# A change to a kernel

A Trainium2 kernel in raw Bass. Each change is traced through the code before it is run; then its result is given, and at the end why.

## The inputs

From the reference program:

~~~python
D_MODEL = 1024
BATCH = 1
SEQ = 1024
DEPTH = 1
DN_HEADS = 8
DN_HEAD_DIM = 64
DN_WIDTH = DN_HEADS * DN_HEAD_DIM
DN_CONV = 3
DN_CHUNK = 64
ATT_GROUPS = ((128, 1), (512, 4), (2048, 16))
N_GROUPS = 3
ATT_HEADS_PER_GROUP = 8
ATT_HEAD_DIM = 64
ATT_HEADS = N_GROUPS * ATT_HEADS_PER_GROUP
ATT_WIDTH = ATT_HEADS * ATT_HEAD_DIM
ATT_OUT_WIDTH = ATT_HEADS_PER_GROUP * ATT_HEAD_DIM
ATT_BLOCK = 64
ALIBI_MAX = 8.0
D_FF = 2816
FFN_CONV = 3
IN_PROJ_SIZES = (3 * DN_WIDTH, DN_WIDTH, 2 * DN_HEADS, 2 * DN_HEADS,
                 ATT_WIDTH, ATT_WIDTH, ATT_WIDTH, D_MODEL, D_MODEL)
D_IN_PROJ = 3 * DN_WIDTH + DN_WIDTH + 4 * DN_HEADS + 3 * ATT_WIDTH + 2 * D_MODEL
EPS = 1e-6
NEG_INF = -1e30
PLE_DIM = 256
NORM_EPS = 1e-6
S5_WIDTH = 512
S5_GROUP = 16
S5_GROUPS = S5_WIDTH // S5_GROUP
S5_STATE = 64
S5_DT_MIN = 1e-3
S5_DT_MAX = 1e-1
LRU_WIDTH = 1280
LRU_HEADS = 10
LRU_HEAD_DIM = LRU_WIDTH // LRU_HEADS
LRU_C = 8.0
CONV_WIDTH = 4
_drawn_inputs = setup_inputs
def setup_inputs(seed=0):
    out = dict(first_inputs(seed))
    for name, value in second_inputs(seed + 1).items():
        if name != "x":
            out[name + "_2"] = value
    return out
def setup_inputs(seed=0):
    import zlib
    import numpy as np
    out = dict(_drawn_inputs(seed))
    spreads = {}
    factors = {'attn_q_norm_w': 8.0,
     'attn_k_norm_w': 8.0,
     's5_a_re_2': 200.0,
     'lru_b_a_2': 50.268,
     'lru_b_x_2': 30.011,
     's5_a_im_2': 36.632,
     's5_log_dt_2': 39.192,
     's5_b_re_2': 49.44,
     's5_b_im_2': 50.256,
     's5_c_re_2': 50.496,
     's5_c_im_2': 49.784}
    for name, (base, spread) in spreads.items():
        noise = np.random.default_rng([zlib.crc32(name.encode()), seed]).standard_normal(out[name].shape)
        drawn = base * np.exp(spread * noise) if base else spread * noise
        out[name] = __import__('jax').numpy.asarray(drawn.astype(out[name].dtype))
    for name, factor in factors.items():
        out[name] = (out[name] * factor).astype(out[name].dtype)
    return out
~~~

## The kernel

This version passes the check below. Parts that the changes do not touch are left out, as marked.

~~~python
from contextlib import ExitStack
import numpy as np
import concourse.bass as bass
from concourse import mybir
F32 = mybir.dt.float32
F32R = mybir.dt.float32r
ALU = mybir.AluOpType
ACT = mybir.ActivationFunctionType
AXX = mybir.AxisListType.X
ds = bass.ds
P = 128
T = 1024
H = T // 2
# ... lines 14 to 19 left out
NT = 8
FT = 22
KB = 1024
DENSE = [
# ... lines 24 to 26 left out
    ("attnout", 4, [4, 4]),
# ... lines 28 to 68 left out
def last_block(name):
    n = 0
    for other, count, tiles in DENSE:
        n += count * len(tiles)
        if other == name:
            return n
# ... lines 75 to 126 left out
def program(nc, a, out):
    with ExitStack() as ctx:
# ... lines 129 to 131 left out
        def once(name):
            first.append(nc.alloc_semaphore(name))
            return first[-1]
        slab = ctx.enter_context(nc.sbuf_tensor("slab", [P, 207 * KB // 4], F32))
        base = nc.lookup_mloc(slab).addr
        def at(name, kb, shape, dt=F32):
            assert kb * KB + int(np.prod(shape[1:])) * 4 <= 207 * KB, name
            return nc.alloc_sbuf_tensor_at(name, shape, dt, offset=base + int(kb * KB))
# ... lines 140 to 155 left out
        IDENT, ONES, BLK = con("ident"), con("ones"), con("blk")
        DP = [ctx.enter_context(nc.psum_tensor(f"DP{i}", [P, T], F32)) for i in range(2)]
        B45 = ctx.enter_context(nc.psum_tensor("B45", [P, T], F32))
        B67 = ctx.enter_context(nc.psum_tensor("B67", [P, T], F32))
# ... lines 160 to 162 left out
        mm_done = sem("mm_done")
# ... lines 164 to 211 left out
        def product(pe, b, hi, lo, tiles=None, within=None):
            pe.wait_ge(w_split, b.n + 1)
            pe.wait_ge(psum_free[b.slot], b.loads - 1)
            for k in range(b.kt):
# ... lines 216 to 219 left out
                for w, x, one, end in ((WH, hi, k == 0, False), (WH, lo, False, False),
                                       (WL, hi, False, k == b.kt - 1)):
                    for half in range(2):
                        mm = pe.matmul(DP[b.slot][:, half * H:half * H + H], w[b.slot][:, k, :],
                                       x[:, k, half * H:half * H + H], start=one, stop=end)
            mm.then_inc(mm_done, 1)
        part_ready = sem("part_ready")
        part_read = sem("part_read")
        def product_into(pe, b, dst, k0, kt, hi, lo):
            for k in range(kt):
                for w, x, one, end in ((WH, hi, k == 0, False), (WH, lo, False, False),
                                       (WL, hi, False, k == kt - 1)):
                    for half in range(2):
                        mm = pe.matmul(dst[:, half * H:half * H + H], w[b.slot][:, k0 + k, :],
                                       x[:, k, half * H:half * H + H], start=one, stop=end)
            return mm
# ... lines 236 to 253 left out
        SQ = [at(f"SQ{i}", S0 + 4 * i, [P, T]) for i in range(2)]
# ... lines 255 to 273 left out
        def norm_pe(pe, c):
            for k in range(KD):
                pe.wait_ge(sq_ready, c.nt + k + 1)
                for half in range(2):
                    mm = pe.matmul(B67[:, half * H:half * H + H], ONES, SQ[k % 2][:, half * H:half * H + H],
                                   start=(k == 0), stop=(k == KD - 1))
                mm.then_inc(sq_used, 1)
# ... lines 281 to 300 left out
        VZ = at("VZ", S0 + 16, [P, 10, 2, P])
        SS = [at(f"SS{i}", S0 + 26 + 2 * i, [P, 2, 256]) for i in range(2)]
        PP = [at(f"PP{i}", S0 + 30 + 2 * i, [P, 2, 256]) for i in range(2)]
        PTS = [at(f"PTS{i}", S0 + 34 + 2 * i, [P, 4, P]) for i in range(2)]
# ... lines 305 to 310 left out
        BANK = [x[:, i * H:i * H + H] for x in (DP[0], DP[1], B45, B67) for i in range(2)]
        SPS, PTP, PVP, SUMS = BANK[4:6], BANK[6], BANK[7][:, 0:P], BANK[7][:, 256:256 + 4 * NT]
        bias_in = once("bias_in")
        rkb_ready, qa_ready, kraw_ready, vr_ready, asq_ready, sums_done, art_ready, rkt_ready, spread_ready, kz_done = (
            once(n) for n in ("rkb_ready", "qa_ready", "kraw_ready", "vr_ready", "asq_ready", "sums_done", "art_ready",
                              "rkt_ready", "spread_ready", "kz_done"))
        vt_ready, vn_ready, sb_ready = once("vt_ready"), once("vn_ready"), once("sb_ready")
        s_ready, s_read, mx_ready, nm_ready, p_ready, pt_ready, pt_evac, pv_ready, pv_evac = (once(n) for n in (
# ... lines 319 to 350 left out
        SEL = at("SEL", S0 + 44, [8, NPAIR, P])
# ... lines 352 to 354 left out
        sel_in = once("sel_in")
        st_t, st_evac, st_step, st_sub, st_exp, st_w = (once(n) for n in (
            "st_t", "st_evac", "st_step", "st_sub", "st_exp", "st_w"))
        wb_ready, wb_used, og_sum, gb_done = (once(n) for n in (
# ... lines 359 to 361 left out
        PAIRS = [B45, B67]
        def attn_pe(pe):
# ... lines 364 to 384 left out
            def values(i, t):
# ... lines 386 to 394 left out
                for h in range(2):
                    for c, (v, _) in enumerate(chunks):
                        n = h * len(chunks) + c
                        mm = pe.matmul(PVP, VZ[:, v, h, :], PTS[t % 2][:, n, :], start=(n == 0),
                                       stop=(n == 2 * len(chunks) - 1))
                mm.then_inc(pv_ready, 1)
# ... lines 401 to 405 left out
            def square_sums(i, pos):
# ... lines 407 to 410 left out
                for t in range(NT):
                    o = 16 * pos + 2 * t
                    sq = ASQ[:, P * t:P * t + P] if pos else att_tokens(i % NG, t)(ASQ[:, :])
                    mm = pe.matmul(SUMS[:, o:o + 2], sq, BLK[:, 0:P:64], start=True, stop=True)
                mm.then_inc(sums_done, 1)
# ... lines 416 to 458 left out
            def spread_w(n):
# ... lines 460 to 466 left out
                for half in range(2):
                    mm = pe.matmul(PAIRS[n % 2][:, half * H:half * H + H], SEL[:, p, :],
                                   STM[g][:, half * H:half * H + H], start=True, stop=True)
                mm.then_inc(wb_ready, 1)
# ... lines 471 to 484 left out
        def attn_act(act):
# ... lines 486 to 511 left out
            def spread_v(i):
# ... lines 513 to 516 left out
                for h in range(2):
                    o = slice(64 * h, 64 * h + 64)
# ... lines 519 to 534 left out
            def take_k(i):
# ... lines 536 to 539 left out
                for h in range(2):
                    r = slice(64 * h, 64 * h + 64)
# ... lines 542 to 611 left out
        def attn_dve(dve):
# ... lines 613 to 647 left out
            def scale_k(i):
                b = att_block(i, 1)
                dve.wait_ge(spread_ready, i + 1)
                for h in range(2):
                    r = slice(64 * h, 64 * h + 64)
# ... lines 653 to 722 left out
                        pool_sums(pool, p)
        def pool_sums(pool, p):
            for g in (1, 2):
                pool.wait_ge(wb_used, NG * p + g + 1)
                if g == 2:
                    pool.wait_ge(og_sum, 2 * p + 1)
                pool.tensor_tensor(OG[0][:, p, :], OG[0][:, p, :], OG[g][:, p, :], ALU.add).then_inc(og_sum, 1)
        SG = [at(f"SG{i}", S0 + 4 * i, [P, T]) for i in range(2)]
        sg_ready, sg_used, mx_done = sem("sg_ready"), sem("sg_used"), sem("mx_done")
        def mix_pe(pe, name):
            with pe.Fori(0, 8) as m:
                product(pe, Block(name, m, 0), XH, XL)
                product(pe, Block(name, m, 1), YH, YL)
        def mix_act(act, name, done):
            with act.Fori(0, 8) as m:
                b = Block(name, m, 0)
                act.wait_ge(mm_done, b.n + 1)
                act.wait_ge(sg_used, m + done)
                act.activation(SG[0][:, :], DP[b.slot][:, :], ACT.Sigmoid).then_inc(sg_ready, 1)
                act.wait_ge(sg_ready, m + (done + 1))
                act.sem_inc(psum_free[b.slot], 1)
        def mix_dve(dve, name, done, add, first):
            with dve.Fori(0, 8) as m:
                b = Block(name, m, 1)
                dve.wait_ge(mm_done, b.n + 1)
                dve.wait_ge(sg_ready, m + (done + 1))
                o = MX[:, ds(m, 1), :].rearrange("p a n -> p (a n)")
                if add:
                    dve.tensor_tensor(SG[1][:, :], SG[0][:, :], DP[b.slot][:, :], ALU.mult).then_inc(sg_used, 1)
                    dve.wait_ge(sg_used, m + (done + 1))
                    dve.tensor_tensor(o, o, SG[1][:, :], ALU.add).then_inc(mx_done, 1)
                else:
                    dve.tensor_tensor(o, SG[0][:, :], DP[b.slot][:, :], ALU.mult).then_inc(sg_used, 1)
                    dve.wait_ge(sg_used, m + (done + 1))
# ... lines 757 to 763 stand in the diff
        XX = [[at(f"XX{v}{e}", 120 + 4 * v + 2 * e, [P, 2, 2, P]) for e in range(2)] for v in range(2)]
        YY = [[at(f"YY{v}{e}", S0 + 38 + 4 * v + 2 * e, [P, 2, 2, P]) for e in range(2)] for v in range(2)]
        CM, SB = at("CM", S0, [P, 6, 2, 64]), at("SB", S0 + 3, [P, 2, P])
        CUM, ABN = at("CUM", S0 + 4, [P, 5, 2, NT, 8]), at("ABN", S0 + 6.5, [P, NT, 48])
        RB = [at(f"RB{e}", S0 + 8 + 2 * e, [P, 2, 2, P]) for e in range(2)]
        PM = [at(f"PM{e}", S0 + 12 + e, [P, 2, 2, 64]) for e in range(2)]
        TMP, V1, V2, OQ = (at(n, S0 + 14 + i, [P, 2, 2, 64]) for i, n in enumerate(("TMP", "V1", "V2", "OQ")))
        KN = at("KN", S0 + 18, [P, NT, P])
        VB = at("VB", S0 + 22, [P, 2, NT, P])
        OD, OSQ = at("OD", S0 + 30, [P, NT, P]), at("OSQ", S0 + 34, [P, NT, P])
        PSC = at("PSC", S0 + 46, [P, 3, 2, NT, 2])
        RK = [at(f"RK{i}", S0 + 46.375 + 0.125 * i, [P, 2, NT, 2]) for i in range(2)]
        EGT = at("EGT", S0 + 46.625, [P, 2 * NT, NPAIR])
        SS16 = at("SS16", S0 + 46.875, [P, 2 * NT])
        VT, CVT = at("VT", 116, [P, T]), at("CVT", 124, [P, T])
        DSQ = at("DSQ", S0 + 38, [P, T])
        mx_dram = nc.dram_tensor("mx_dram", [P, KD, T], F32, kind="Internal").ap()
        AB = at("AB", 96, [48, T])
        AB1, AB2 = at("AB1", 100, [16, T]), at("AB2", 104, [16, T])
        NEA = at("NEA", 108, [16, 1])
        PT_X, PT_U, PT_E = BANK[0:2], BANK[2:4], BANK[4:6]
        PT_V, PT_S = BANK[6], BANK[7]
        cm_in, mx_out = once("cm_in"), once("mx_out")
        mx_in = [once(f"mx_in{i}") for i in range(4)]
        ab_set, ab_act, ab_dve, abt, abn_ready, cum_ps, cum_act, cum_dve = (once(n) for n in (
# ... lines 789 to 796 stand in the diff
        lp_ready, lpm_ready, lxt_ready, lx_ready, lu_ready, ly_ready = ([once(f"{n}{e}") for e in range(2)] for n in (
            "lp_ready", "lpm_ready", "lxt_ready", "lx_ready", "lu_ready", "ly_ready"))
        ks_ready, qs_ready, tmp_ready, oq_ready, v_ps, v1_ready, v2_ready, ds_ready, qkv_ready, st_ready, oqs_ready, \
            o_done = (once(n) for n in ("ks_ready", "qs_ready", "tmp_ready", "oq_ready", "v_ps", "v1_ready", "v2_ready",
                                        "ds_ready", "qkv_ready", "st_ready", "oqs_ready", "o_done"))
        o_sq, o_red, o_w, o_root, o_scale, o_norm, o_turned, oa_done = (once(n) for n in (
            "o_sq", "o_red", "o_w", "o_root", "o_scale", "o_norm", "o_turned", "oa_done"))
        NL = 6
        NGRP = NPAIR * NT
        def grp(n):
            return n // NT, n % NT, n % 2, n // 2 % 2
        def chunk(s, d):
            return 7 - s if d else s
        def toks(s, d):
            return slice(P * chunk(s, d), P * chunk(s, d) + P)
        def updates(n):
            return n // NT * 7 + n % NT
        def twice(v):
            return v.rearrange("p (a k) -> p a k", a=1).broadcast_to([P, 2, P])
        def part(x, l, t):
            return x.rearrange("p (m t b) -> p t m b", t=2, b=2 << l)[:, t]
        def halves(y, l):
            b = 2 << l
# ... lines 820 to 825 stand in the diff
            sp.wait_ge(gb_done, m + 1)
            sp.dma_start(mx_dram[:, m, :], GB[m][:, :]).then_inc(mx_out, 16)
        def mx_fill(sp):
            sp.wait_ge(mx_out, 128)
            sp.wait_ge(qkv_ready, NGRP - 2)
            sp.dma_start(MX[:, 0:2, :], mx_dram[:, 0:2, :]).then_inc(mx_in[0], 16)
            for e in range(2):
                sp.wait_ge(lu_ready[e], 16 * NL)
            sp.dma_start(MX[:, 4:6, :], mx_dram[:, 4:6, :]).then_inc(mx_in[2], 16)
            sp.dma_start(MX[:, 6:8, :], mx_dram[:, 6:8, :]).then_inc(mx_in[3], 16)
            sp.wait_ge(qkv_ready, NGRP)
            sp.dma_start(MX[:, 2:4, :], mx_dram[:, 2:4, :]).then_inc(mx_in[1], 16)
        def out_block(m):
            return Block("attnout", m // 2, m % 2)
        def attnout_pe(pe):
            def ab_turn(k):
                if k == 2:
                    pe.wait_ge(ab_act, 5)
                    pe.wait_ge(ab_dve, 2)
                    for c in range(NT):
                        tr = pe.transpose(B45[:, 48 * c:48 * c + 48], AB[:, P * c:P * c + P], IDENT[0:48, 0:48])
                    tr.then_inc(abt, 1)
            def cum_sums(k):
                if k == 2:
                    pe.wait_ge(abn_ready, 1)
                    for kind in range(2):
                        for d in range(2):
                            o = H + (2 * kind + d) * 64
                            mm = pe.matmul(B45[:, o:o + 64].rearrange("p (c h) -> p c h", h=8),
                                           con("ones") if kind else con("tri", d, P), ABN[:, :, 8 * d:8 * d + 8],
                                           start=True, stop=True)
                    mm.then_inc(cum_ps, 1)
            for m in range(8):
                product(pe, out_block(m), YHB, YL, None if m else lambda k: ((yh_ready, k + 1), (yl_ready, k + 1)),
                        within={3: ab_turn, 5: cum_sums}.get(m))
# ... lines 861 to 871 left out
        def attnout_dve(dve):
            dve.wait_ge(og_sum, 2 * NPAIR)
            dve.memset(AB[:, :], 0.0).then_inc(ab_set, 1)
            for m in range(8):
# ... lines 876 to 886 left out
                if m == 5:
# ... lines 888 to 894 left out
                    for h in range(2):
                        r = slice(64 * h, 64 * h + 64)
                        dve.tensor_copy(EGT[r, :, :], CUM[r, 3].rearrange("p d c (q h) -> p h (d c) q", h=2)[:, h]
                                        ).then_inc(cum_dve, 1)
        def delta_pe(pe):
            def scan1(n):
# ... lines 901 to 903 left out
                else:
                    pe.wait_ge(st_zero, p + 1)
                    pe.wait_ge(vb_ready, p + 1)
                for d in range(2):
                    mm = pe.matmul(PT_S[:, P * d:P * d + P], KQ[:, 0, toks(s, d)], SB[:, d, :], start=True, stop=True)
                mm.then_inc(ks_ready, 1)
                if n:
                    pe.wait_ge(o_done, n)
                for d in range(2):
                    mm = pe.matmul(PT_V[:, P * d:P * d + P], KQ[:, 1, toks(s, d)], SB[:, d, :], start=True, stop=True)
                mm.then_inc(qs_ready, 1)
            def scan2(n):
                p, s, e, v = grp(n)
                pe.wait_ge(ly_ready[e], NL * (n // 2 + 1))
                pe.wait_ge(tmp_ready, n + 1)
                pe.wait_ge(oq_ready, n + 1)
                for d in range(2):
                    for h in range(2):
                        o = 256 + P * d + 64 * h
                        mm = pe.matmul(PT_V[:, o:o + 64], YY[v][e][:, d, h, :], TMP[:, d, h, :], start=True, stop=True)
                mm.then_inc(v_ps, 1)
            def scan3(n):
                p, s, e, v = grp(n)
                if s < 7:
                    pe.wait_ge(v2_ready, updates(n) + 1)
                    for d in range(2):
                        mm = pe.matmul(PT_S[:, 256 + P * d:256 + P * d + P], KN[:, chunk(s, d), :],
                                       V2[:, d].rearrange("p h n -> p (h n)"), start=True, stop=True)
                    mm.then_inc(ds_ready, 1)
                pe.wait_ge(v1_ready, n + 1)
                for d in range(2):
                    for h in range(2):
                        o = P * d + 64 * h
                        mm = pe.matmul(PT_V[:, o:o + 64], DQ[v][e][:, d, h, 1, :], V1[:, d, h, :], start=True, stop=True)
                mm.then_inc(qkv_ready, 1)
            def spread_g(n):
                p, s, e, v = grp(n)
                pe.wait_ge(rb_ready, n + 1)
                if n >= 2:
                    pe.wait_ge(y0_ready, n - 1)
                else:
                    pe.wait_ge(cum_dve, 4)
                for d in range(2):
                    mm = pe.matmul(PT_E[e][:, 256 * d:256 * d + 256], ONES, RB[e][:, d].rearrange("p h n -> p (h n)"),
                                   start=True, stop=True)
                mm.then_inc(r_ready, 1)
# ... lines 950 to 968 stand in the diff
                        tr = pe.transpose(PT_E[e][:, o:o + P], DQ[v][e][:, d, h, 0, :], IDENT)
                tr.then_inc(a_turned, 1)
            def turn_x0(n):
                p, s, e, v = grp(n)
                pe.wait_ge(x0_ready, n + 1)
                for d in range(2):
                    for h in range(2):
                        o = P * (2 * d + h)
                        tr = pe.transpose(PT_E[e][:, o:o + P], XX[v][e][:, d, h, :], IDENT)
                tr.then_inc(x_turned, 1)
            def times_a(n, l):
                p, s, e, v = grp(n)
                if l == 0:
                    pe.wait_ge(y0_ready, n + 1)
                if n // 2 * NL + l:
                    pe.wait_ge(ly_ready[e], n // 2 * NL + l)
                for d in range(2):
                    for h in range(2):
                        o = 64 * (2 * d + h)
                        mm = pe.matmul(PT_U[e][:, o:o + 64].rearrange("p (m b) -> p m b", b=2 << l),
                                       AA[v][e][:, d, h, :], part(YY[v][e][:, d, h, :], l, 1 - d), start=True, stop=True)
                mm.then_inc(lp_ready[e], 1)
            def turn_y(n, l):
                p, s, e, v = grp(n)
                if n // 2 * 5 + l > 1:
                    pe.wait_ge(lx_ready[e], n // 2 * 5 + l - 1)
                for d in range(2):
                    for h in range(2):
                        o = P * (2 * d + h)
                        tr = pe.transpose(PT_X[e][:, o:o + P], YY[v][e][:, d, h, :], IDENT)
                tr.then_inc(lxt_ready[e], 1)
            def times_x(n, l):
                p, s, e, v = grp(n)
                pe.wait_ge(lpm_ready[e], n // 2 * NL + l + 1)
                if l:
                    pe.wait_ge(lx_ready[e], n // 2 * 5 + l)
                for d in range(2):
                    for h in range(2):
                        o = 256 + 64 * (2 * d + h)
                        mm = pe.matmul(PT_U[e][:, o:o + 64], XX[v][e][:, d, h, :], PM[e][:, d, h, :],
                                       start=True, stop=True)
                mm.then_inc(lu_ready[e], 1)
# ... lines 1011 to 1017 left out
            def square_sums(p, i):
                pe.wait_ge(dsq_ready, 2 * p + i + 1)
                pe.wait_ge(kn_ready, p + 1)
                if i:
                    pe.wait_ge(rt_ready, 2 * p + 1)
                for c in range(NT):
                    o = 16 * i + 2 * c
                    mm = pe.matmul(PT_S[:, o:o + 2], DSQ[:, P * c:P * c + P], BLK[:, 0:P:64], start=True, stop=True)
                mm.then_inc(ss_ready, 1)
            def scans_first(p):
                a, b = NT * p - 2, NT * p - 1
                def hook(k):
                    if p and k == 1:
                        scan1(a)
                    if p < NPAIR and k == 2:
                        spread_g(NT * p)
                    if p and k == 3:
                        scan2(a)
                    if p < NPAIR and k == 4:
                        spread_g(NT * p + 1)
                    if p and k == 5:
                        scan3(a)
                    if p and k == 7:
                        scan1(b)
                return hook
            def scans_last(p):
                b = NT * p - 1
                def hook(k):
                    if p and k == 1:
                        scan2(b)
                    if p and k == 3:
                        scan3(b)
                    if k == 6:
                        pe.wait_ge(cv_silu, 3 * p + 1)
                        if p:
                            pe.wait_ge(o_done, NT * p)
                        for c in range(NT):
                            tr = pe.transpose(B67[:, P * c:P * c + P], KQ[:, 0, P * c:P * c + P], IDENT)
                        tr.then_inc(k_turned, 1)
                return hook
            def during_v(p):
                def hook(k):
                    if k == 1:
# ... lines 1061 to 1067 stand in the diff
            def during_z(p):
                def hook(k):
                    if p and k == 0:
# ... lines 1071 to 1077 stand in the diff
                        turn_a(NT * p + 1)
                    if k == 7:
                        pe.wait_ge(cv_silu, 3 * p + 3)
                        if p:
                            pe.wait_ge(oa_done, p)
                        else:
                            pe.wait_ge(rt_ready, 2)
                        for c in range(NT):
                            tr = pe.transpose(B67[:, P * c:P * c + P], VT[:, P * c:P * c + P], IDENT)
                        tr.then_inc(v_turned, 1)
                return hook
            def between(p, m, q):
                if m:
                    a = NT * p + 2 * m - 2
                    if q == 0:
                        scan1(a)
                    if q == 1:
                        scan2(a)
                    if q == 2:
                        scan3(a)
                    if q == 3:
                        scan1(a + 1)
                    if q == 4:
                        scan2(a + 1)
                    if q == 5:
                        scan3(a + 1)
                if m < 3:
                    n = NT * p + 2 * m + 2
                    if q == 0:
# ... lines 1107 to 1123 stand in the diff
                    if q == 11:
                        turn_x0(n + 1)
            for p in range(NPAIR):
                if p:
                    for e in range(2):
                        pe.wait_ge(lx_ready[e], 5 * 4 * p)
                product(pe, Block("dn", p, 0), XH, XL, within=scans_first(p))
                if p:
                    for e in range(2):
                        pe.wait_ge(ly_ready[e], NL * 4 * p)
                product(pe, Block("dn", p, 1), XH, XL, within=scans_last(p))
                product(pe, Block("dn", p, 2), XH, XL, within=during_v(p))
                product(pe, Block("dn", p, 3), XH, XL, within=during_z(p))
                turn_x0(NT * p)
                turn_x0(NT * p + 1)
                freed(pe, Block("dn", p, 2))
                freed(pe, Block("dn", p, 3))
                pe.wait_ge(cm_in, 16)
                for m in range(4):
                    a = NT * p + 2 * m
                    for l in range(NL):
                        times_a(a, l)
                        times_a(a + 1, l)
                        if l:
                            turn_y(a, l)
                            turn_y(a + 1, l)
                        between(p, m, 2 * l)
                        times_x(a, l)
                        times_x(a + 1, l)
                        between(p, m, 2 * l + 1)
            for e in range(2):
                pe.wait_ge(lx_ready[e], 5 * 16)
                pe.wait_ge(ly_ready[e], NL * 16)
            product(pe, Block("mixa", 0, 0), XH, XL, within=scans_first(NPAIR))
            scan2(NGRP - 1)
# ... lines 1159 to 1178 left out
        def delta_act(act):
# ... lines 1180 to 1200 left out
            def exponential(n):
                e = n % 2
                act.wait_ge(ex_ready, n + 1)
                act.activation(RB[e][:, :, :, :], RB[e][:, :, :, :], ACT.Exp).then_inc(e_ready, 1)
            def take_a(n):
                p, s, e, v = grp(n)
                act.wait_ge(a_turned, n + 1)
                for d in range(2):
                    for h in range(2):
                        o = P * (2 * d + h)
                        cp = act.activation(AA[v][e][:, d, h, :], PT_E[e][:, o:o + P], ACT.Copy,
                                            scale=PSC[:, 0, d, chunk(s, d), h:h + 1])
                cp.then_inc(aa_ready, 1)
            def take_y0(n):
                p, s, e, v = grp(n)
                act.wait_ge(x_turned, n + 1)
                act.activation(YY[v][e][:, :, :, :].rearrange("p d h n -> p (d h n)"), PT_E[e], ACT.Copy).then_inc(
# ... lines 1218 to 1223 left out
            def conv_mid(p, pos):
                b, i = Block("dn", p, pos), (1, 0, 2)[pos]
                act.wait_ge(mm_done, b.n + 1)
                if 3 * p + pos:
                    act.wait_ge(cv_silu, 3 * p + pos)
# ... lines 1229 to 1231 left out
                act.activation(CVT[:, :], DP[b.slot][:, :], ACT.Copy, scale=COL[:, o:o + 1]).then_inc(cv_mid, 1)
            def conv_silu(p, pos):
                act.wait_ge(cv_dve, 6 * p + 2 * pos + 2)
                dst = (KQ[:, 0, :], KQ[:, 1, :], VT[:, :])[pos]
                act.activation(dst, CVT[:, :], ACT.Silu).then_inc(cv_silu, 1)
                if pos < 2:
                    act.wait_ge(cv_silu, 3 * p + pos + 1)
                    if 2 * p + pos:
                        act.wait_ge(ss_ready, 2 * p + pos)
                    act.activation(DSQ[:, :], dst, ACT.Square).then_inc(dsq_ready, 1)
            def root(p, i):
                act.wait_ge(ss_ready, 2 * p + i + 1)
                act.activation(RK[p % 2][:, i].rearrange("p c h -> p (c h)"), PT_S[:, 16 * i:16 * i + 16], ACT.Sqrt,
                               bias=EPS).then_inc(rt_ready, 1)
            def o_square(p):
                act.wait_ge(o_done, NT * p + NT)
                act.activation(OSQ[:, :, :], OD[:, :, :], ACT.Square).then_inc(o_sq, 1)
            def o_roots(p):
                act.wait_ge(o_w, 2 * p + 2)
                act.activation(SS16[:, :], SS16[:, :], ACT.Sqrt, bias=EPS).then_inc(o_root, 1)
            def between(p, m, q):
                if m:
                    a = NT * p + 2 * m - 2
                    if q == 0:
                        scale_qs(a)
                    if q == 1:
                        values(a)
                    if q == 3:
                        scale_qs(a + 1)
                    if q == 4:
                        values(a + 1)
                if m < 3:
                    n = NT * p + 2 * m + 2
                    if q == 2:
# ... lines 1266 to 1274 stand in the diff
                    if q == 11:
                        take_y0(n + 1)
            for p in range(NPAIR):
                a, b = NT * p - 2, NT * p - 1
                if p:
                    scale_qs(a)
                exponential(NT * p)
                if p:
                    values(a)
                exponential(NT * p + 1)
                if p:
                    scale_qs(b)
                conv_mid(p, 0)
                if p:
                    values(b)
                conv_silu(p, 0)
                if p:
                    o_square(p - 1)
                act.wait_ge(k_turned, p + 1)
                act.activation(KN[:, :, :].rearrange("p c n -> p (c n)"), B67[:, :], ACT.Copy).then_inc(kn_ready, 1)
                conv_mid(p, 1)
                root(p, 0)
                if p:
                    o_roots(p - 1)
                conv_silu(p, 1)
                conv_mid(p, 2)
                root(p, 1)
                conv_silu(p, 2)
                take_a(NT * p)
                take_a(NT * p + 1)
                z = Block("dn", p, 3)
                act.wait_ge(mm_done, z.n + 1)
                act.activation(OA[:, p, :], DP[z.slot][:, :], ACT.Silu).then_inc(z_ready, 1)
                act.wait_ge(z_ready, p + 1)
                act.sem_inc(psum_free[z.slot], 1)
                take_y0(NT * p)
                take_y0(NT * p + 1)
                for m in range(4):
                    a = NT * p + 2 * m
                    for l in range(NL):
                        if l:
                            take_x(a, l)
                            take_x(a + 1, l)
                        between(p, m, 2 * l)
                        between(p, m, 2 * l + 1)
            for n in (NGRP - 2, NGRP - 1):
                scale_qs(n)
                values(n)
            o_square(NPAIR - 1)
            o_roots(NPAIR - 1)
        def delta_dve(dve):
            def exponents(n):
                p, s, e, v = grp(n)
                dve.wait_ge(r_ready, n + 1)
                for d in range(2):
                    for h in range(2):
                        o, i = 256 * d + P * h, 2 * p + h
                        x = dve.scalar_tensor_tensor(out=RB[e][:, d, h, :], in0=PT_E[e][:, o:o + P],
                                                     scalar=CUM[:, 0, d, chunk(s, d), i:i + 1], in1=con("mneg", d, P),
                                                     op0=ALU.subtract, op1=ALU.add)
# ... lines 1335 to 1344 stand in the diff
                x.then_inc(dec_ready, 1)
            def residual(n):
                p, s, e, v = grp(n)
                dve.wait_ge(ks_ready, n + 1)
                for d in range(2):
                    for h in range(2):
                        o, c = P * d + 64 * h, chunk(s, d)
                        x = dve.scalar_tensor_tensor(out=TMP[:, d, h, :], in0=PT_S[:, o:o + 64],
                                                     scalar=PSC[:, 1, d, c, h:h + 1],
                                                     in1=VB[:, d, c, 64 * h:64 * h + 64], op0=ALU.mult, op1=ALU.add)
                x.then_inc(tmp_ready, 1)
            def update(n):
                p, s, e, v = grp(n)
                dve.wait_ge(ds_ready, updates(n) + 1)
                for d in range(2):
                    for h in range(2):
                        r, o = slice(64 * h, 64 * h + 64), 256 + P * d + 64 * h
                        x = SB[r, d, 64 * h:64 * h + 64]
                        c = NT * d + chunk(s, d)
                        x = dve.scalar_tensor_tensor(out=x, in0=x, scalar=EGT[r, c, p:p + 1], in1=PT_S[r, o:o + 64],
                                                     op0=ALU.mult, op1=ALU.add)
                x.then_inc(st_ready, 1)
            def outputs(n):
                p, s, e, v = grp(n)
                dve.wait_ge(qkv_ready, n + 1)
                if s < 4:
                    dve.wait_ge(oq_ready, n + 1)
                else:
                    dve.wait_ge(oqs_ready, 4 * p + s - 3)
                for d in range(2):
                    x = dve.tensor_tensor(OD[:, chunk(s, d), :], PT_V[:, P * d:P * d + P],
                                          OQ[:, d].rearrange("p h n -> p (h n)"), ALU.add)
                x.then_inc(o_done, 1)
            def masked(n, l):
                p, s, e, v = grp(n)
# ... lines 1380 to 1420 left out
                                  ALU.mult).then_inc(o_norm, 1)
            def o_out(p):
                dve.wait_ge(o_turned, p + 1)
                dve.wait_ge(z_ready, p + 1)
                dve.scalar_tensor_tensor(out=OA[:, p, :], in0=B67[:, :], scalar=col("dnw"), in1=OA[:, p, :],
                                         op0=ALU.mult, op1=ALU.mult).then_inc(oa_done, 1)
            def inverse_root(p, i):
                dve.wait_ge(rt_ready, 2 * p + i + 1)
                r = RK[p % 2][:, i].rearrange("p c h -> p (c h)")
                dve.reciprocal(r, r).then_inc(rk_ready, 1)
                dve.wait_ge(rk_ready, 2 * p + i + 1)
            def between(p, m, q):
                if m:
                    a = NT * p + 2 * m - 2
                    if q == 0:
                        residual(a)
                    if q == 2:
                        update(a)
                        outputs(a)
                    if q == 3:
                        residual(a + 1)
                    if q == 5:
                        update(a + 1)
                        outputs(a + 1)
                if m < 3:
                    n = NT * p + 2 * m + 2
                    if q == 1:
                        exponents(n)
                    if q == 3:
                        exponents(n + 1)
                    if q == 4:
                        decayed(n, 0)
                    if q == 5:
                        decayed(n + 1, 0)
                    if q == 6:
# ... lines 1456 to 1464 stand in the diff
                    residual(a)
                exponents(NT * p)
                if p:
                    update(a)
                    outputs(a)
                exponents(NT * p + 1)
                if p:
                    residual(b)
                taps(p, 0)
                if p:
# ... lines 1475 to 1485 stand in the diff
                inverse_root(p, 0)
                rk = RK[p % 2][:, 0].rearrange("p (d c) h -> p d c h", d=1).broadcast_to([P, 2, NT, 2])
                dve.tensor_tensor(PSC[:, 0], beta(p), rk, ALU.mult)
                for i in (1, 2):
                    dve.tensor_tensor(PSC[:, i], CUM[:, i, :, :, 2 * p:2 * p + 2], rk, ALU.mult)
                if p:
                    o_scaled(p - 1)
                decayed(NT * p, 0)
                decayed(NT * p + 1, 0)
                if p:
                    o_out(p - 1)
                taps(p, 2)
                inverse_root(p, 1)
                decayed(NT * p, 1)
                decayed(NT * p + 1, 1)
                dve.wait_ge(v_turned, p + 1)
                for d in range(2):
                    x = dve.tensor_tensor(VB[:, d].rearrange("p c (h n) -> p c h n", h=2),
                                          B67[:, :].rearrange("p (c h n) -> p c h n", c=NT, h=2),
                                          beta(p)[:, d].rearrange("p c (h k) -> p c h k", k=1).broadcast_to(
                                              [P, NT, 2, 64]), ALU.mult)
                x.then_inc(vb_ready, 1)
                dve.wait_ge(vb_ready, p + 1)
                dve.wait_ge(st_zero, p + 1)
                for m in range(4):
                    a = NT * p + 2 * m
                    for l in range(NL):
                        masked(a, l)
                        masked(a + 1, l)
                        between(p, m, 2 * l)
                        corrected(a, l)
                        corrected(a + 1, l)
                        between(p, m, 2 * l + 1)
            a, b = NGRP - 2, NGRP - 1
            residual(a)
# ... lines 1521 to 1527 left out
        def delta_pool(pool):
            def spread(n):
                p, s, e, v = grp(n)
                if n >= 2:
                    pool.wait_ge(dec_ready, 2 * n - 2)
# ... lines 1533 to 1560 left out
            pool.wait_ge(mm_done, last_block("attnout"))
# ... lines 1562 to 1713 left out
        BZ = at("BZ", 8, [P, 2, NP5, 16])
# ... lines 1715 to 1730 left out
        s5p_in, pr_chain, pr_dt, pr_angle, pr_act, pr_xb, pr_ca, pr_kl, pr_ep = (once(n) for n in (
            "s5p_in", "pr_chain", "pr_dt", "pr_angle", "pr_act", "pr_xb", "pr_ca", "pr_kl", "pr_ep"))
        pr_w1t, pr_w1, pr_kps, pr_ks, pr_zero, pr_out = (once(n) for n in (
            "pr_w1t", "pr_w1", "pr_kps", "pr_ks", "pr_zero", "pr_out"))
        HALF = [x[:, i * H:i * H + H] for x in BANKS for i in range(2)]
# ... lines 1736 to 1771 left out
        def prep_pe(pe):
# ... lines 1773 to 1782 left out
            for n in range(8):
                g = n % 2
                r = slice(64 * g, 64 * g + 64)
                for i in range(4):
                    t = 4 * (n // 2) + i
                    for ri in range(2):
                        mm = pe.matmul(HALF[n][0:16, P * i:P * i + P], BZ[r, ri, t, :],
                                       KL[r, ri, t].rearrange("p j c -> p (j c)"), start=(ri == 0), stop=(ri == 1))
                mm.then_inc(pr_kps, 1)
# ... lines 1792 to 1896 left out
        with nc.Block() as block:
            @block.sync
            def _(sp):
# ... lines 1900 to 1934 left out
                sp.wait_ge(mm_done, last_block("mixa"))
# ... lines 1936 to 1970 left out
            def _(act):
# ... lines 1972 to 1981 left out
                mx_split(act, None, 0, MX, last_block("mixa"))
# ... lines 1983 to 2030 left out
        SV = [at(f"SV{i}", S0 + 32.5 + 4 * i, [P, 2, 4, P]) for i in range(2)]
# ... lines 2032 to 2035 left out
        WS = [at(f"WS{i}", 70 + 4 * i, [P, 2, 4, P]) for i in range(2)]
# ... lines 2037 to 2077 left out
        def s5_pe(pe):
# ... lines 2079 to 2098 left out
            for b in range(4):
                pe.wait_ge(ws_in[b % 2], 16 * (b // 2 + 1))
                for ri in range(2):
                    for i in range(4):
                        for g in range(2):
                            mm = pe.matmul(HALF[2 * b + ri][64 * g:64 * g + 64, P * i:P * i + P],
                                           WS[b % 2][:, ri, i, 64 * g:64 * g + 64], U5[:, 2 * (4 * b + i) + g, :],
                                           start=True, stop=True)
                mm.then_inc(p_ps, 1)
# ... lines 2108 to 2113 left out
            for b in range(4):
# ... lines 2115 to 2117 left out
                for g in range(2):
                    r = slice(64 * g, 64 * g + 64)
                    for i in range(4):
# ... lines 2121 to 2123 left out
                        mm = pe.matmul(o, SV[b % 2][r, 1, i, :], WS[b % 2][r, 1, i, :], start=False, stop=True)
                mm.then_inc(y_ps, 1)
# ... lines 2126 to 2135 left out
        def s5_act(act):
# ... lines 2137 to 2182 left out
            act.wait_ge(mm_done, last_block("glu"))
# ... lines 2184 to 2258 left out
        def s5_pool(pool):
# ... lines 2260 to 2272 left out
            for p in range(NPAIR):
                pool.wait_ge(yh_ready, 8 + p + 1)
                pool.wait_ge(mm_done, last_block("glu"))
# ... lines 2276 to 2348 left out
        def lru_act(act):
# ... lines 2350 to 2358 left out
            act.wait_ge(mm_done, last_block("mixs"))
# ... lines 2360 to 2480 left out
        def lru_pool(pool):
            pool.wait_ge(mm_done, last_block("mixs"))
# ... lines 2483 to 2532 left out
        def end_act(act):
            act.wait_ge(mm_done, last_block("lru"))
# ... lines 2535 to 2544 left out
            mx_split(act, None, KD, MX, last_block("gatel"))
# ... lines 2546 to 2771 left out
~~~

## The check

Each version is built for the chip and then run in the instruction-level simulator with its race detector on. The run must end, and the outputs must be finite and agree with the reference within bounds. A version can fail by a data race, a semaphore race, a deadlock, NaN or inf, wrong values, a read of memory that it has not written, or a refusal by the build. The simulator fills memory that was never written with NaN and refuses most reads of bytes that still belong to an earlier tile. The race detector takes semaphore waits and drains, with what follows from them, as order. Queue order serves between TensorE's matmuls and transposes, except in the row-tile case below; on another engine it does not order a compute instruction's write after an earlier compute instruction's read, whatever the distance. It also counts as data races, when nothing orders them, two engines on one PSUM bank and 32-partition quadrant, reads included; two matmuls from different row tiles of one tiling mode into one bank and quadrant; and two Pool instructions in which different Q7 cores both read or both write the same 16 partitions, the cores being counted from each operand's start partition. A wait on an engine's compute instruction covers its earlier compute instructions. Most reads of SBUF or PSUM bytes last written under another tensor's name are refused, padding included.

## Change 1, to the kernel above

~~~diff
--- before.py
+++ after.py
@@ -757,7 +757,7 @@
                     dve.sem_inc(mx_done, 1)
                 dve.wait_ge(mx_done, m + (done + 1))
                 dve.sem_inc(psum_free[b.slot], 1)
-        KQ, KZ = at("KQ", 64, [P, 2, T]), at("KZ", 72, [P, 2, T])
+        KQ = at("KQ", 64, [P, 2, T])
         OA = at("OA", 80, [P, NPAIR, T])
         DQ = [[at(f"DQ{v}{e}", 96 + 8 * v + 4 * e, [P, 2, 2, 2, P]) for e in range(2)] for v in range(2)]
         AA = [[at(f"AA{v}{e}", 112 + 4 * v + 2 * e, [P, 2, 2, P]) for e in range(2)] for v in range(2)]
@@ -789,8 +789,8 @@
             "ab_set", "ab_act", "ab_dve", "abt", "abn_ready", "cum_ps", "cum_act", "cum_dve"))
         cv_mid, cv_dve, cv_silu, dsq_ready, ss_ready, rt_ready, rk_ready, z_ready = (once(n) for n in (
             "cv_mid", "cv_dve", "cv_silu", "dsq_ready", "ss_ready", "rt_ready", "rk_ready", "z_ready"))
-        kz_ready, k_turned, kn_ready, v_turned, vb_ready, st_zero = (once(n) for n in (
-            "kz_ready", "k_turned", "kn_ready", "v_turned", "vb_ready", "st_zero"))
+        k_turned, kn_ready, v_turned, vb_ready, st_zero = (once(n) for n in (
+            "k_turned", "kn_ready", "v_turned", "vb_ready", "st_zero"))
         rb_ready, r_ready, ex_ready, e_ready, g_ready, dec_ready, a_turned, aa_ready, x0_part, x0_ready, x_turned, \
             y0_ready = (once(n) for n in ("rb_ready", "r_ready", "ex_ready", "e_ready", "g_ready", "dec_ready",
                                           "a_turned", "aa_ready", "x0_part", "x0_ready", "x_turned", "y0_ready"))
@@ -820,6 +820,8 @@
             whole = y[:, :, :, :]
             row = whole.ap[0]
             return bass.AP(whole.tensor, whole.offset + b, ap=[[row[0], row[1]], [2 * P - b, 2], [2 * b, P // b], [1, b]])
+        def turn_of(n, d):
+            return n // 2 * 4 + 2 * d + n % 2 + 1
         def beta(p):
             return ABN[:, :, 32:48].rearrange("p c (d h) -> p d c h", d=2)[:, :, :, 2 * p:2 * p + 2]
         def mx_spill(sp, m):
@@ -950,19 +952,20 @@
             def gram(n, d):
                 p, s, e, v = grp(n)
                 if d == 0:
-                    pe.wait_ge(ex_ready, n + 1)
+                    pe.wait_ge(ex_ready, n // 2 * 2 + 2)
                     if s < 2:
-                        pe.wait_ge(kz_ready, p + 1)
                         pe.wait_ge(cv_silu, 3 * p + 2)
                 else:
-                    pe.wait_ge(dec_ready, 2 * n + 1)
-                for h in range(2):
-                    mm = pe.matmul(PT_E[e][:, 256 * h:256 * h + 256].rearrange("p (a n) -> p a n", a=2),
-                                   KZ[:, h, toks(s, d)], KQ[:, :, toks(s, d)], start=True, stop=True)
+                    pe.wait_ge(dec_ready, turn_of(n + 1, 0))
+                for i in range(2):
+                    for h in range(2):
+                        r = slice(64 * h, 64 * h + 64)
+                        mm = pe.matmul(PT_E[h][:, 256 * i:256 * i + 256].rearrange("p (a n) -> p a n", a=2),
+                                       KQ[r, 0, toks(s + i, d)], KQ[r, :, toks(s + i, d)], start=True, stop=True)
                 mm.then_inc(g_ready, 1)
             def turn_a(n):
                 p, s, e, v = grp(n)
-                pe.wait_ge(dec_ready, 2 * n + 2)
+                pe.wait_ge(dec_ready, turn_of(n // 2 * 2 + 1, 1))
                 for d in range(2):
                     for h in range(2):
                         o = P * (2 * d + h)
@@ -1061,7 +1064,6 @@
                         square_sums(p, 0)
                     if k == 5:
                         gram(NT * p, 0)
-                        gram(NT * p + 1, 0)
                     if k == 7:
                         square_sums(p, 1)
                 return hook
@@ -1071,7 +1073,6 @@
                         turn_o(p - 1)
                     if k == 2:
                         gram(NT * p, 1)
-                        gram(NT * p + 1, 1)
                     if k == 4:
                         turn_a(NT * p)
                     if k == 5:
@@ -1107,17 +1108,12 @@
                         spread_g(n)
                     if q == 1:
                         spread_g(n + 1)
-                    if q == 3:
+                    if q == 4:
                         gram(n, 0)
-                    if q == 4:
-                        gram(n + 1, 0)
-                    if q == 5:
+                    if q == 6:
                         gram(n, 1)
-                    if q == 6:
-                        gram(n + 1, 1)
-                    if q == 7:
+                    if q == 8:
                         turn_a(n)
-                    if q == 8:
                         turn_a(n + 1)
                     if q == 10:
                         turn_x0(n)
@@ -1266,9 +1262,8 @@
                         exponential(n)
                     if q == 4:
                         exponential(n + 1)
-                    if q == 7:
+                    if q == 8:
                         take_a(n)
-                    if q == 8:
                         take_a(n + 1)
                     if q == 10:
                         take_y0(n)
@@ -1335,10 +1330,10 @@
                 x.then_inc(ex_ready, 1)
             def decayed(n, d):
                 p, s, e, v = grp(n)
-                dve.wait_ge(g_ready, 2 * n + d + 1)
+                dve.wait_ge(g_ready, n // 2 * 2 + d + 1)
                 dve.wait_ge(e_ready, n + 1)
                 for h in range(2):
-                    x = dve.scalar_tensor_tensor(out=DQ[v][e][:, d, h], in0=PT_E[e][:, 256 * h:256 * h + 256].rearrange(
+                    x = dve.scalar_tensor_tensor(out=DQ[v][e][:, d, h], in0=PT_E[h][:, 256 * e:256 * e + 256].rearrange(
                                                      "p (a n) -> p a n", a=2),
                                                  scalar=RK[p % 2][:, 0, chunk(s, d), h:h + 1],
                                                  in1=twice(RB[e][:, d, h, :]), op0=ALU.mult, op1=ALU.mult)
@@ -1456,9 +1451,6 @@
                         decayed(n, 1)
                     if q == 7:
                         decayed(n + 1, 1)
-            dve.wait_ge(mm_done, last_block("attnout"))
-            for h in range(2):
-                dve.memset(KZ[64 - 64 * h:128 - 64 * h, h, :], 0.0)
             for p in range(NPAIR):
                 a, b = NT * p - 2, NT * p - 1
                 if p:
@@ -1475,11 +1467,6 @@
                     outputs(b)
                     dve.wait_ge(qs_ready, NT * p)
                 dve.memset(SB[:, :, :], 0.0).then_inc(st_zero, 1)
-                dve.wait_ge(cv_silu, 3 * p + 1)
-                for h in range(2):
-                    r = slice(64 * h, 64 * h + 64)
-                    x = dve.tensor_copy(KZ[r, h, :], KQ[r, 0, :])
-                x.then_inc(kz_ready, 1)
                 if p:
                     o_sums(p - 1)
                 taps(p, 1)
~~~

### Trace

Step 1. The hunks, in order.
- KZ at 72 KB is dropped; KQ stays at 64 KB.
- Semaphore `kz_ready` is dropped.
- `turn_of(n, d)` = n//2*4 + 2d + n%2 + 1 is added.
- `gram` handles a pair: K=64 slices of KQ, head h into `PT_E[h]` (bank 4+h), member i into columns 256*i; its waits change, and `turn_a`'s wait changes.
- `during_v`, `during_z` and PE `between` make one gram call per pair and direction; both `turn_a` calls sit at q 8.
- ACT runs both `take_a` calls at q 8.
- `decayed` waits `g_ready` at n//2*2+d+1 and reads `PT_E[h]` at 256*e.
- DVE loses the `mm_done` wait, the KZ memsets, the `cv_silu` wait and the KZ copies.

Step 2. Values. The old stationary operand was head h's half of K with zeros in the other 64 rows, so those rows added nothing. The new one contracts `KQ[r, 0, ...]` with `KQ[r, :, ...]` over 64 rows, which is the same product. Is the placement consistent? Gram gets even n only, so e=0 matches i=0 and n+1 has e=1, s+1, matching i=1 and `toks(s + i, d)`. For n=14, s=6 and s+1=7, in range. `decayed` reads `PT_E[h][:, 256*e:256*e+256]`: right head, right member.

Step 3. Legality. lhsT is [64,128] and rhs [64,2,128], both starting at partition 0 or 64; the output is 128 partitions by 256 fp32, 1 KiB inside one 2 KiB bank. `start=True` for i=1 clears has_written bits in the bank but not the data of i=0, as the Trainium skill's PSUM page says, and nothing accumulates there later.

Step 4. Row tiles. Rows 0-63 and 64-127 are different row tiles of one mode and must not share a bank and quadrant when nothing orders them. All h=0 matmuls go to bank 4 and all h=1 matmuls to bank 5, for both i and both d. The full-array writers of these banks (`spread_g`, `turn_a`, `turn_x0`) are separated by waits, traced below. The increment sits on the last matmul; the TensorE page says matmuls complete in program order, so it covers the h=0 ones too.

Step 5. Counts of `dec_ready`. DVE order is (n,0), (n+1,0), (n,1), (n+1,1), each adding 1. For pair 0 the values are 1, 2, 3, 4; for n=8: 17, 18, 19, 20; for n=30: 61 to 64. `turn_of` gives exactly these.
- gram(n,1) waits `turn_of(n + 1, 0)`: 2, 18, 62, so both readers of d=0 are finished in both banks.
- Both turn_a calls wait `turn_of(n//2*2+1, 1)`: 4, 20, 64, so all four reads are done and DQ is complete.
The old turn_a(0) waited only 2, yet DQ's d=1 part lands at 3. That was closed by the old gram(1,1), which waited 3 earlier on PE. The new wait of 4 replaces it and is stronger.

Step 6. Counts of `g_ready`: two per pair. Pair 0: 1, 2; n=8: 9, 10; n=30: 31, 32. `decayed(31,1)` waits 30+1+1=32, which equals the final total.

Step 7. First overwrite of the spread values. gram(n,0) now writes both banks, so both `exponents` reads must be finished. `ex_ready` at n//2*2+2 is 2, 10, 32: both done. Those imply `r_ready` for both, whose `spread_g` waited for the earlier `take_y0` of each bank. ACT reads of bank 4 or 5 are therefore over before gram.

Step 8. turn_a(n+1) writes bank 5 while take_a(n) may read bank 4: different banks. turn_x0(n) still waits `x0_ready`. The Pool body behind it is left out and unchanged. Pool's `spread` waits `dec_ready` at 2n-2, and any chain from there through aa_ready now begins at a wait at least as strong.

Step 9. Deadlock, steady loop, between slots.
- PE q4 gram waits for exponents(n+1), DVE q3; that needs spread_g(n+1), PE q1, and residual's scan1(a+1), PE q3. All earlier.
- DVE q4 decayed(n,0) needs PE q4, which comes before PE's times_x of l=2.
- PE q6 needs DVE q5, whose update(a+1) and outputs(a+1) need scan3(a+1), PE q5.
- DVE q6 and q7 need PE q6. PE q8 needs DVE q7, whose corrected l=3 needs times_x l=3, before PE q7.
- ACT q8 take_a follows take_x l=4, fed by turn_y l=4, issued on PE before its q8. No cycle.

Step 10. Deadlock, prologue. gram(8p,0) at k=5 of block 2 needs `cv_silu` 3p+2; ACT gets there after root(p,0), fed by square_sums at k=1. gram(8p,1) at k=2 of block 3 needs dec 16p+2, both before `taps(p, 2)` on DVE. turn_a at k=4 needs dec 16p+4, issued on DVE before its `v_turned` wait. That closes.

Step 11. Waits that left with the removed blocks.
- `kz_ready` in gram: it vouched for the K copy. Gram now reads KQ itself, and `cv_silu` at 3p+2 covers both KQ halves for s<2; later s use the same data.
- `mm_done` of attnout on DVE: the next DVE instruction is exponents(0), which waits `r_ready` 1 from a matmul issued after all attnout products. That covers the PE reads.
- `cv_silu` 3p+1 on DVE: did taps(p,1) need it before touching CVT? ACT's conv_mid(p,1) waits that value before writing CVT and incrementing `cv_mid`. The body of `taps` is left out; it consumes that ACT output.
- `st_zero` stays on the SB memset, and scan1 waits it itself.

Step 12. KQ overwrite by conv_silu(p+1,0): ACT has passed `scale_qs` of the last group, whose qs_ready matmul follows every gram of p. DQ reuse by decayed(n+1,0) stays behind outputs(a+1), which waits `qkv_ready`. No printed read of KZ or wait on `kz_ready` remains.

Step 13. No fault is found. The riskiest new access is the pair gram writing both PT_E banks from two row tiles. The bank choice `PT_E[h]` closes the row-tile conflict, and the waits `ex_ready, n // 2 * 2 + 2` and `dec_ready, turn_of(n + 1, 0)` close the DVE conflict. The residual doubt is in the unprinted `taps` and Pool lines. The forecast is a pass.

Verdict before the run: it passes the check (chance of passing: 90 in 100).

### Result

The version passed the check. It also gave the right result on a Trainium2 chip.

## Why change 1 passed

A near version failed with a data race:

~~~text
PsumBankConflict: PSUM bank conflict (core 0): DVE READ(B45) and the earlier PE WRITE(B45) both use PSUM bank 4, partitions 0-31, and nothing orders them: the earlier instruction is PE instruction #3817 and engine DVE is only synchronized with PE instructions through #3816.
Prior Instruction I-12242 :  PE Matmult wait:S[cv_silu]>=2 out=[dt.float32@B45_set+256:[[1024, 128], [1, 256]]] in=[dt.float32@KQ_114_set+128:[[2048, 64], [1024, 2], [1, 128]], dt.float32@KQ_114_set+128:[[2048, 64], [1, 128]]] start_tensor_calc=True stop_tensor_calc=True tile_size=(64, 128) tile_position=(0, 0) 
[cut]
~~~

From that version to this one:

~~~diff
--- before.py
+++ after.py
@@ -957,9 +957,10 @@
                         pe.wait_ge(cv_silu, 3 * p + 2)
                 else:
-                    pe.wait_ge(dec_ready, turn_of(n, 0))
-                for h in range(2):
-                    mm = pe.matmul(PT_E[h][:, 256 * e:256 * e + 256].rearrange("p (a n) -> p a n", a=2),
-                                   KQ[64 * h:64 * h + 64, 0, toks(s, d)], KQ[64 * h:64 * h + 64, :, toks(s, d)],
-                                   start=True, stop=True)
+                    pe.wait_ge(dec_ready, turn_of(n + 1, 0))
+                for i in range(2):
+                    for h in range(2):
+                        r = slice(64 * h, 64 * h + 64)
+                        mm = pe.matmul(PT_E[h][:, 256 * i:256 * i + 256].rearrange("p (a n) -> p a n", a=2),
+                                       KQ[r, 0, toks(s + i, d)], KQ[r, :, toks(s + i, d)], start=True, stop=True)
                 mm.then_inc(g_ready, 1)
             def turn_a(n):
@@ -1064,5 +1065,4 @@
                     if k == 5:
                         gram(NT * p, 0)
-                        gram(NT * p + 1, 0)
                     if k == 7:
                         square_sums(p, 1)
@@ -1074,5 +1074,4 @@
                     if k == 2:
                         gram(NT * p, 1)
-                        gram(NT * p + 1, 1)
                     if k == 4:
                         turn_a(NT * p)
@@ -1112,8 +1111,6 @@
                     if q == 4:
                         gram(n, 0)
-                        gram(n + 1, 0)
                     if q == 6:
                         gram(n, 1)
-                        gram(n + 1, 1)
                     if q == 8:
                         turn_a(n)
@@ -1334,5 +1331,5 @@
             def decayed(n, d):
                 p, s, e, v = grp(n)
-                dve.wait_ge(g_ready, turn_of(n, d))
+                dve.wait_ge(g_ready, n // 2 * 2 + d + 1)
                 dve.wait_ge(e_ready, n + 1)
                 for h in range(2):
~~~

Each head's scores now have a PSUM bank of their own, and both groups of a pair share that bank. The easiest break is therefore DVE reading one group's columns while PE writes the other's.

One line placement prevents it. `mm.then_inc(g_ready, 1)` follows the loops over `i` and `h`, so one increment covers all four matmuls, and `decayed` waits `n // 2 * 2 + d + 1`. For pair 0, d=0 that value is 1, and it arrives after both banks are written.

The near version called `gram(n + 1, 0)` separately. Its `decayed` waited `turn_of(n, d)`, which is 1 for n=0 and holds after `gram(0, 0)` alone. The message shows #3817 writing `B45_set+256` from KQ offset 128. That is the h=0 matmul of `gram(1, 0)`. DVE was synchronized only through #3816, likely the last matmul of `gram(0, 0)`; the DVE read is likely `decayed(0, 0)`.

The deciding rule comes from the message and the PSUM page: two engines on one bank and quadrant need an order, disjoint columns included.

`turn_of(n + 1, 0)` closes the reverse case. The near `gram(0, 1)` waited only 1, so it could write both banks during `decayed(1, 0)`; that failure is not run.

The trace in hindsight. The forecast was right. Steps 4 to 6 decide it: the increment sits on the last matmul, `g_ready` takes 1 and 2 for pair 0, and `dec_ready` 2 guards `gram(n, 1)`.

Step 13 is incomplete: "close the DVE conflict" credits only `ex_ready` and `dec_ready`. Those order earlier DVE reads before gram's writes. The order of both members' writes before `decayed` comes from the single `g_ready` increment per pair and direction, the point on which the near version failed. Step 6 counted it without naming this risk.

The other counts recompute as written. Step 8 (Pool), step 11 (`taps`) and step 12 (`scale_qs`) rested on left-out lines. The simulator pass settles those doubts for the checker, and the chip run gave the right result.

To carry over. When several groups' matmuls are repacked into shared PSUM banks, check that the semaphore a DVE reader waits on fires only after every group's write to that bank and quadrant, or that the later write waits for that read, and that the next writer waits for all groups' reads. Disjoint columns do not help.
